# Sharing the weight-residual (low part) computation between the GpSimd and vector engines during the gated-delta pairs

A Trainium2 kernel in raw Bass, reviewed for correctness before it was run.

## The reference

~~~python
import math
import jax
import jax.numpy as jnp
from jax import lax
import numpy as np
D_MODEL = 2048
BATCH = 1
SEQ = 256
DEPTH = 1
HEAD_DIM = 128
D_MIX = D_MODEL
N_MIX_HEADS = D_MIX // HEAD_DIM
RET_HEADS = N_MIX_HEADS // 4
GDN_HEADS = (N_MIX_HEADS - RET_HEADS) // 2
MOBA_HEADS = N_MIX_HEADS - RET_HEADS - GDN_HEADS
RET_W = RET_HEADS * HEAD_DIM
GDN_W = GDN_HEADS * HEAD_DIM
MOBA_W = MOBA_HEADS * HEAD_DIM
IN_WIDTH = 4 * RET_W + 4 * GDN_W + 2 * GDN_HEADS + 4 * MOBA_W
RET_CHUNK = 128
GDN_CHUNK = 64
GDN_CONV = 4
MOBA_BLOCK = 256
MOBA_TOP_K = 3
MOBA_Q_BLOCK = 64
RMS_EPS = 1e-6
kernel_name = 'hymba_style_retention_gdn_moba_block'
def rms_norm(x, w):
    x32 = x.astype(jnp.float32)
    y = x32 * lax.rsqrt(jnp.mean(x32 * x32, axis=-1, keepdims=True) + RMS_EPS)
    return (y * w).astype(x.dtype)
def l2_norm(x):
    x32 = x.astype(jnp.float32)
    return (x32 * lax.rsqrt(jnp.sum(x32 * x32, axis=-1, keepdims=True) + RMS_EPS)).astype(x.dtype)
def to_heads(t, n_heads):
    b, s, _ = t.shape
    return t.reshape(b, s, n_heads, -1).transpose(0, 2, 1, 3)
def from_heads(t):
    b, h, s, d = t.shape
    return t.transpose(0, 2, 1, 3).reshape(b, s, h * d)
def causal_depthwise_conv(x, w):
    k, c = w.shape
    return lax.conv_general_dilated(x, w[:, None, :].astype(x.dtype), window_strides=(1,),
                                    padding=[(k - 1, 0)], dimension_numbers=('NWC', 'WIO', 'NWC'),
                                    feature_group_count=c)
def retention(q, k, v):
    in_dtype = v.dtype
    q, k, v = (t.astype(jnp.float32) for t in (q, k, v))
    b, h, s, d = q.shape
    c = RET_CHUNK
    n = s // c
    q = q.reshape(b, h, n, c, d)
    k = k.reshape(b, h, n, c, d)
    v = v.reshape(b, h, n, c, d)
    log_gamma = jnp.log1p(-jnp.exp2(-5.0 - jnp.arange(h, dtype=jnp.float32)))[:, None]
    pos = jnp.arange(c, dtype=jnp.float32)
    diff = pos[:, None] - pos[None, :]
    decay_mat = jnp.where(diff >= 0, jnp.exp(jnp.maximum(diff, 0.0) * log_gamma[:, :, None]), 0.0)
    scores = jnp.einsum('bhncd,bhnsd->bhncs', q, k) * decay_mat[None, :, None]
    intra = jnp.einsum('bhncs,bhnse->bhnce', scores, v)
    k_w = k * jnp.exp((c - 1 - pos) * log_gamma)[None, :, None, :, None]
    kv = jnp.einsum('bhncd,bhnce->nbhde', k_w, v)
    chunk_decay = jnp.exp(c * log_gamma)[:, :, None]
    def step(state, kv_n):
        return state * chunk_decay + kv_n, state
    _, s_prev = lax.scan(step, jnp.zeros((b, h, d, d), jnp.float32), kv)
    q_w = q * jnp.exp((pos + 1.0) * log_gamma)[None, :, None, :, None]
    cross = jnp.einsum('bhncd,nbhde->bhnce', q_w, s_prev)
    return (intra + cross).reshape(b, h, s, d).astype(in_dtype)
def gated_delta_rule(q, k, v, g, beta):
    in_dtype = v.dtype
    q, k, v, g, beta = (t.astype(jnp.float32) for t in (q, k, v, g, beta))
    b, h, s, d = q.shape
    c = GDN_CHUNK
    n = s // c
    q = q.reshape(b, h, n, c, d)
    k = k.reshape(b, h, n, c, d)
    v = v.reshape(b, h, n, c, d)
    g_cum = jnp.cumsum(g.reshape(b, h, n, c), axis=-1)
    beta = beta.reshape(b, h, n, c)
    causal = jnp.tril(jnp.ones((c, c), dtype=bool))
    strict = jnp.tril(jnp.ones((c, c), dtype=bool), -1)
    decay = jnp.exp(jnp.where(causal, g_cum[..., :, None] - g_cum[..., None, :], -jnp.inf))
    k_beta = k * beta[..., None]
    m = jnp.where(strict, jnp.einsum('bhncd,bhnsd->bhncs', k_beta, k) * decay, 0.0)
    rhs = jnp.concatenate([k_beta * jnp.exp(g_cum)[..., None], v * beta[..., None]], axis=-1)
    wu = lax.linalg.triangular_solve(m + jnp.eye(c, dtype=jnp.float32), rhs, left_side=True,
                                     lower=True, unit_diagonal=True)
    w, u = wu[..., :d], wu[..., d:]
    qk = jnp.einsum('bhncd,bhnsd->bhncs', q, k) * decay
    q_g = q * jnp.exp(g_cum)[..., None]
    g_last = g_cum[..., -1]
    k_g = k * jnp.exp(g_last[..., None] - g_cum)[..., None]
    def step(state, inp):
        q_n, k_n, w_n, u_n, qk_n, gl_n = inp
        v_new = u_n - jnp.einsum('bhcd,bhde->bhce', w_n, state)
        o = jnp.einsum('bhcd,bhde->bhce', q_n, state) + jnp.einsum('bhcs,bhse->bhce', qk_n, v_new)
        state = state * jnp.exp(gl_n)[..., None, None] + jnp.einsum('bhcd,bhce->bhde', k_n, v_new)
        return state, o
    xs = tuple(jnp.moveaxis(t, 2, 0) for t in (q_g, k_g, w, u, qk, g_last))
    _, o = lax.scan(step, jnp.zeros((b, h, d, d), jnp.float32), xs)
    return jnp.moveaxis(o, 0, 2).reshape(b, h, s, d).astype(in_dtype)
def moba_attention(q, k, v):
    b, h, s, d = q.shape
    n_blocks = -(-s // MOBA_BLOCK)
    s_pad = n_blocks * MOBA_BLOCK
    pad = ((0, 0), (0, 0), (0, s_pad - s), (0, 0))
    q, k, v = jnp.pad(q, pad), jnp.pad(k, pad), jnp.pad(v, pad)
    k_blocks = k.reshape(b, h, n_blocks, MOBA_BLOCK, d)
    v_blocks = v.reshape(b, h, n_blocks, MOBA_BLOCK, d)
    k_mean = jnp.mean(k_blocks.astype(jnp.float32), axis=3)
    k_sel = min(MOBA_TOP_K, n_blocks)
    scale = d ** -0.5
    slopes = jnp.exp2(-8.0 * jnp.arange(1, h + 1, dtype=jnp.float32) / h)
    bi = jnp.arange(b)[:, None, None, None]
    hi = jnp.arange(h)[None, :, None, None]
    blk_off = jnp.arange(MOBA_BLOCK)
    def one_query_block(i):
        start = i * MOBA_Q_BLOCK
        own = start // MOBA_BLOCK
        qc = lax.dynamic_slice_in_dim(q, start, MOBA_Q_BLOCK, axis=2)
        qpos = start + jnp.arange(MOBA_Q_BLOCK)
        gate = jnp.einsum('bhqd,bhnd->bhqn', qc.astype(jnp.float32), k_mean)
        gate = jnp.where(jnp.arange(n_blocks) < own, gate, -jnp.inf)
        gval, gidx = lax.top_k(gate, k_sel)
        sel_ok = jnp.isfinite(gval)
        k_g = k_blocks[bi, hi, gidx]
        kpos = gidx[..., None] * MOBA_BLOCK + blk_off
        dist_sel = (qpos[None, None, :, None, None] - kpos).astype(jnp.float32)
        s_sel = (jnp.einsum('bhqd,bhqjsd->bhqjs', qc, k_g).astype(jnp.float32) * scale
                 - slopes[None, :, None, None, None] * dist_sel)
        s_sel = jnp.where(sel_ok[..., None], s_sel, -jnp.inf)
        own_k = lax.dynamic_slice_in_dim(k, own * MOBA_BLOCK, MOBA_BLOCK, axis=2)
        own_v = lax.dynamic_slice_in_dim(v, own * MOBA_BLOCK, MOBA_BLOCK, axis=2)
        own_pos = own * MOBA_BLOCK + blk_off
        dist_own = (qpos[:, None] - own_pos[None, :]).astype(jnp.float32)
        s_own = (jnp.einsum('bhqd,bhsd->bhqs', qc, own_k).astype(jnp.float32) * scale
                 - slopes[:, None, None] * dist_own)
        s_own = jnp.where(own_pos[None, :] <= qpos[:, None], s_own, -jnp.inf)
        logits = jnp.concatenate([s_sel.reshape(b, h, MOBA_Q_BLOCK, k_sel * MOBA_BLOCK), s_own], axis=-1)
        p = jax.nn.softmax(logits, axis=-1)
        p_sel = p[..., :k_sel * MOBA_BLOCK].reshape(b, h, MOBA_Q_BLOCK, k_sel, MOBA_BLOCK)
        p_own = p[..., k_sel * MOBA_BLOCK:]
        v_g = v_blocks[bi, hi, gidx]
        o = jnp.einsum('bhqjs,bhqjsd->bhqd', p_sel, v_g) + jnp.einsum('bhqs,bhsd->bhqd', p_own, own_v)
        return o.astype(q.dtype)
    out = lax.map(one_query_block, jnp.arange(s_pad // MOBA_Q_BLOCK))
    out = jnp.moveaxis(out, 0, 2).reshape(b, h, s_pad, d)
    return out[:, :, :s]
def hybrid_layer(x, norm_w, w_in, conv_w, a_log, dt_bias, ret_norm_w, gdn_norm_w, q_norm_w, k_norm_w, w_out):
    h = rms_norm(x, norm_w)
    proj = jnp.einsum('btd,de->bte', h, w_in)
    sizes = (RET_W,) * 4 + (3 * GDN_W, GDN_W, GDN_HEADS, GDN_HEADS) + (MOBA_W,) * 4
    offsets = [int(o) for o in np.cumsum(sizes)[:-1]]
    rq, rk, rv, rg, gqkv, gz, ga, gb, mq, mk, mv, mz = jnp.split(proj, offsets, axis=-1)
    o_ret = retention(to_heads(rq, RET_HEADS), to_heads(rk, RET_HEADS) * HEAD_DIM ** -0.5,
                      to_heads(rv, RET_HEADS))
    y_ret = from_heads(rms_norm(o_ret, ret_norm_w[:, None, :])) * jax.nn.silu(rg)
    qkv = jax.nn.silu(causal_depthwise_conv(gqkv, conv_w))
    gq, gk, gv = jnp.split(qkv, 3, axis=-1)
    gq = l2_norm(to_heads(gq, GDN_HEADS)) * HEAD_DIM ** -0.5
    gk = l2_norm(to_heads(gk, GDN_HEADS))
    gv = to_heads(gv, GDN_HEADS)
    beta = jax.nn.sigmoid(gb.astype(jnp.float32)).transpose(0, 2, 1)
    g = (-jnp.exp(a_log.astype(jnp.float32))
         * jax.nn.softplus(ga.astype(jnp.float32) + dt_bias.astype(jnp.float32))).transpose(0, 2, 1)
    o_gdn = gated_delta_rule(gq, gk, gv, g, beta)
    y_gdn = from_heads(rms_norm(o_gdn, gdn_norm_w)) * jax.nn.silu(gz)
    mq = rms_norm(to_heads(mq, MOBA_HEADS), q_norm_w)
    mk = rms_norm(to_heads(mk, MOBA_HEADS), k_norm_w)
    o_moba = moba_attention(mq, mk, to_heads(mv, MOBA_HEADS))
    y_moba = from_heads(o_moba) * jax.nn.silu(mz)
    y = jnp.concatenate([y_ret, y_gdn, y_moba], axis=-1)
    return x + jnp.einsum('bte,ed->btd', y, w_out).astype(x.dtype)
def setup_inputs(seed: int = 0) -> dict:
    key = jax.random.key(seed)
    ks = jax.random.split(key, 12)
    f32 = jnp.float32
    x = jax.random.normal(ks[0], (BATCH, SEQ, D_MODEL), f32)
    norm_w = 1.0 + 0.02 * jax.random.normal(ks[1], (DEPTH, D_MODEL), f32)
    w_in = jax.random.normal(ks[2], (DEPTH, D_MODEL, IN_WIDTH), f32) * D_MODEL ** -0.5
    conv_w = jax.random.normal(ks[3], (DEPTH, GDN_CONV, 3 * GDN_W), f32) * GDN_CONV ** -0.5
    a_log = jnp.log(jax.random.uniform(ks[4], (DEPTH, GDN_HEADS), f32, minval=1.0, maxval=16.0))
    dt = jnp.exp(jax.random.uniform(ks[5], (DEPTH, GDN_HEADS), f32,
                                    minval=math.log(1e-3), maxval=math.log(0.1)))
    dt_bias = dt + jnp.log(-jnp.expm1(-dt))
    ret_norm_w = 1.0 + 0.02 * jax.random.normal(ks[6], (DEPTH, RET_HEADS, HEAD_DIM), f32)
    gdn_norm_w = 1.0 + 0.02 * jax.random.normal(ks[7], (DEPTH, HEAD_DIM), f32)
    q_norm_w = 1.0 + 0.02 * jax.random.normal(ks[8], (DEPTH, HEAD_DIM), f32)
    k_norm_w = 1.0 + 0.02 * jax.random.normal(ks[9], (DEPTH, HEAD_DIM), f32)
    w_out = jax.random.normal(ks[10], (DEPTH, D_MIX, D_MODEL), f32) * D_MIX ** -0.5
    return {'x': x, 'norm_w': norm_w, 'w_in': w_in, 'conv_w': conv_w, 'a_log': a_log,
            'dt_bias': dt_bias, 'ret_norm_w': ret_norm_w, 'gdn_norm_w': gdn_norm_w,
            'q_norm_w': q_norm_w, 'k_norm_w': k_norm_w, 'w_out': w_out}
def reference(x, norm_w, w_in, conv_w, a_log, dt_bias, ret_norm_w, gdn_norm_w, q_norm_w, k_norm_w, w_out):
    for layer in range(DEPTH):
        x = hybrid_layer(x, norm_w[layer], w_in[layer], conv_w[layer], a_log[layer], dt_bias[layer],
                         ret_norm_w[layer], gdn_norm_w[layer], q_norm_w[layer], k_norm_w[layer],
                         w_out[layer])
    return x
_drawn_inputs = setup_inputs
def setup_inputs(seed=0):
    import zlib
    import numpy as np
    out = dict(_drawn_inputs(seed))
    spreads = {}
    factors = {'norm_w': 3.392, 'ret_norm_w': 8.0, 'gdn_norm_w': 8.0, 'q_norm_w': 8.0, 'k_norm_w': 8.0}
    for name, (base, spread) in spreads.items():
        noise = np.random.default_rng([zlib.crc32(name.encode()), seed]).standard_normal(out[name].shape)
        drawn = base * np.exp(spread * noise) if base else spread * noise
        out[name] = jnp.asarray(drawn.astype(out[name].dtype))
    for name, factor in factors.items():
        out[name] = (out[name] * factor).astype(out[name].dtype)
    return out
~~~

## The kernel before

This version passed the check below.

Parts that the change does not touch are left out, as marked.

~~~python
from contextlib import ExitStack
import numpy as np
import concourse.bass as bass
from concourse import mybir
F32 = mybir.dt.float32
F32R = mybir.dt.float32r
ALU = mybir.AluOpType
ACT = mybir.ActivationFunctionType
AX = mybir.AxisListType
P = 128
D = 2048
T = 256
C = T // P
KC = D // P
RET, GDN, MOBA = 4, 6, 6
RET_COL = 0
GDN_COL = 4 * RET * P
AB_COL = GDN_COL + 4 * GDN * P
MOBA_COL = AB_COL + 2 * GDN
AB = 2 * GDN
EPS = 1e-6
SCALE = float(P) ** -0.5
CONV = 4
PAD = CONV - 1
TK = 2
TPH = KC // TK
UPT = 4 * TK
HEADS = RET + GDN + MOBA
GROUPS = HEADS + D // 512
NRAW, NSPLIT, LEAD = 8, 4, 3
TILES = GROUPS * TPH
PAIRS = [("gdn", 0), ("gdn", 1), ("gdn", 2), ("ret", 0), ("ret", 1), ("moba", 0), ("moba", 1), ("moba", 2)]
Y_BLOCK = {"ret": 0, "gdn": RET, "moba": RET + GDN}
POOL_LO = (0, 2)
LOW_AT = 4
LEVELS = 7
HALF = P // 2
HALVES = [(0, 0), (2, HALF), (1, 0), (3, HALF), (0, HALF), (2, 0), (1, HALF), (3, 0)]
K_ID, K_UP, K_ONE = 0, P, 2 * P
K_POW = 3 * P
K_FIRST = K_POW + 8
K_LEVEL = K_FIRST
K_DECAY = K_LEVEL + (LEVELS - 2) * HALF
K_DIST = K_DECAY + RET * P
K_FIRST_T = K_DIST + 3 * P
K_STACK = K_FIRST_T + HALF
K_KDEC = K_STACK + HALF
K_QDEC = K_KDEC + RET
K_COLS = K_QDEC + RET
R_NORM = 0
R_CONV = R_NORM + KC
R_RET = R_CONV + CONV * 3 * GDN
R_GDN = R_RET + RET
R_Q = R_GDN + 1
R_K = R_Q + 1
R_ROWS = R_K + 1
START = -14
U_GDN = {"gram": START, "ktr": 12, "vtok": 36, "t5": 60, "x6": 64, "y6": 68, "v0": 72, "s1": 77, "ks": 81, "v1": 86, "o": 91,
         "tr": 109}
for _l in range(1, LEVELS - 1):
    U_GDN[f"x{_l}"] = 12 * _l - 8
    U_GDN[f"y{_l}"] = 12 * _l - 4
U_FIRST = 100
LATE = 8
U_RET = {"gram": START + 2, "s1": -4, "qs": 4, "o": 4, "tr": 24}
U_MOBA = {"nrm": START + 2, "bc": 2, "score": 8, "pt": 26, "o": 34}
def constants():
    t = np.zeros((P, K_COLS), np.float64)
    p, c = np.arange(P)[:, None], np.arange(P)[None, :]
    t[:, K_ID:K_ID + P] = p == c
    t[:, K_UP:K_UP + P] = p <= c
    t[:, K_ONE:K_ONE + P] = 1
    c2 = np.arange(HALF)[None, :]
    for l in range(1, LEVELS - 1):
        b = 2 ** l
        t[:, K_LEVEL + (l - 1) * HALF:K_LEVEL + l * HALF] = ((p // b) % 2 == 1) & (c2 // b == p % HALF // b - 1)
    for h in range(RET):
        lg = np.log1p(-2.0 ** (-5.0 - h))
        t[:, K_DECAY + h * P:K_DECAY + (h + 1) * P] = np.where(c >= p, np.exp(np.maximum(c - p, 0) * lg), 0) * SCALE
        t[:, K_KDEC + h] = np.exp((P - 1 - np.arange(P)) * lg) * SCALE
        t[:, K_QDEC + h] = np.exp((np.arange(P) + 1) * lg)
    t[:, K_FIRST_T:K_FIRST_T + HALF] = np.where((c2 % 2 == 1) & (p % HALF == c2 - 1), -1, 0)
    t[:, K_STACK:K_STACK + HALF] = p % HALF == c2
    s = np.arange(2 * P)[None, :]
    t[:, K_DIST:K_DIST + P] = np.where(c <= p, c - p, -1e30)
    t[:, K_DIST + P:K_DIST + 3 * P] = np.where(s <= p + P, s - p - P, -1e30)
    t[:, K_POW:K_POW + 8] = -0.5
    return t.astype(np.float32)
def layer(nc, x, norm_w, w_in, conv_w, a_log, dt_bias, ret_norm_w, gdn_norm_w, q_norm_w, k_norm_w, w_out,
          table, out):
    ctx = ExitStack()
    with ctx:
        def sb(name, shape, dt=F32):
            return ctx.enter_context(nc.sbuf_tensor(name, shape, dt))
        sems = {}
        def S(name):
            if name not in sems:
                sems[name] = ctx.enter_context(nc.semaphore(name))
            return sems[name]
        w_raw = sb("w_raw", [P, NRAW, TK * 512])
        w_hi = sb("w_hi", [P, NSPLIT, TK * 512], F32R)
        w_lo = sb("w_lo", [P, NSPLIT, TK * 512], F32R)
        hT = sb("hT", [P, KC, 2, T], F32R)
        yT = sb("yT", [P, KC, 2, T], F32R)
        cst = sb("cst", [P, K_COLS])
        prow = sb("prow", [R_ROWS, P])
        pcol = sb("pcol", [P, R_ROWS])
        raw = sb("raw", [P, 2, 4, PAD + T])
        cv = sb("cv", [P, 2 * 3 * T])
        th = sb("th", [P, 2 * 3 * T])
        kq = sb("kq", [P, 2, C, 2, P])
        sq = sb("sq", [P, 2, C, 2, P])
        vT = sb("vT", [P, 2, T])
        zg = sb("zg", [P, 2, 2, T])
        dd = sb("dd", [P, 4, P])
        ee = sb("ee", [P, 4, P])
        er = sb("er", [P, 4, P])
        mT = sb("mT", [P, 4, P])
        aT = sb("aT", [P, 4, P])
        vr = sb("vr", [P, 4, P])
        ktok = sb("ktok", [P, 2, P])
        gm = sb("gm", [P, 4, HALF])
        gs = sb("gs", [P, 4, HALF])
        gt = sb("gt", [P, 4, P])
        xs = sb("xs", [P, 4, HALF])
        sq_o = sb("sq_o", [P, P])
        v0 = sb("v0", [P, 2, P])
        v0s = sb("v0s", [P, 2, P])
        v1 = sb("v1", [P, 2, P])
        st = sb("st", [P, 2, P])
        os_ = sb("os", [P, 2, C, P])
        on = sb("on", [P, 2, C, P])
        yf = sb("yf", [P, 2, T])
        ab = sb("ab", [P, 16, C, GDN])
# ... lines 135 to 138 left out
        pj = [ctx.enter_context(nc.psum_tensor(f"pj{s}", [P, 512], F32)) for s in range(4)]
        mx_all = ctx.enter_context(nc.psum_tensor("mx", [P, 4, 512], F32))
# ... lines 141 to 165 left out
        def place(t, r):
            g, q = t // TPH, t % TPH
            if g == 0:
                return r // TK, q * TK + r % TK
            return q // 2, q % 2 * UPT + r
        def block_of(tile, g, s, r):
            if g == 0:
# ... lines 173 to 176 left out
        def lo_count(n, vec):
            v = sum(q < n for q in POOL_LO)
            return n - v if vec else v
        def wait_lo(eng, n):
            if n not in POOL_LO:
                eng.wait_ge(S("lo_vec"), lo_count(n + 1, True))
            else:
                eng.wait_ge(S("lo_pool"), lo_count(n + 1, False))
        def wait_used(eng, n):
            g, q = n // TPH, n % TPH
            if g == 0 and q < TPH - 1:
                eng.wait_ge(S("tile_used"), q + 1)
            elif g < HEADS and (g == 0 or q % 2):
                eng.wait_ge(S("proj_done"), 4 * g + q // 2 + 1)
            elif g < HEADS:
                eng.wait_ge(S("tile_used"), TPH - 1 + (g - 1) * TPH // 2 + q // 2 + 1)
            elif q < TPH - 1:
                eng.wait_ge(S("tile_used"), TPH - 1 + (HEADS - 1) * TPH // 2 + (TPH - 1) * (g - HEADS) + q + 1)
            else:
                eng.wait_ge(S("out_psum"), 2 * (g + 1 - HEADS))
        def finished(v):
# ... lines 198 to 200 left out
            if g == 0:
                return (0, (rest - 57) // 2) if rest >= 57 and rest % 2 else None
            return (g, rest // 16) if rest % 16 == 15 else None
        def conv_at(h, i):
            at = (3 * h + i) * T
            return cv[:, at:at + T]
        def low_part(eng, n, name):
            eng.wait_ge(S("hi_done"), n + 1)
            eng.tensor_tensor(w_lo[:, n % NSPLIT, :], w_raw[:, n % NRAW, :],
# ... lines 210 to 212 left out
        def _(sp):
# ... lines 214 to 216 left out
            def load(n):
                group, q = n // TPH, n % TPH
                rows = slice(q * TK * P, (q + 1) * TK * P)
                if n >= NRAW:
# ... lines 221 to 224 left out
                if group < HEADS:
                    kind, j = PAIRS[group // 2]
                    heads = {"gdn": GDN, "ret": RET, "moba": MOBA}[kind]
                    col = {"gdn": GDN_COL, "ret": RET_COL, "moba": MOBA_COL}[kind]
                    h = 2 * j + group % 2
                    if group == 0:
# ... lines 231 to 235 left out
                    else:
                        s = q // 2
                        rows = slice(q % 2 * UPT * P, (q % 2 + 1) * UPT * P)
                        src = w_in[0, rows, col + (s * heads + h) * P:col + (s * heads + h + 1) * P].rearrange("(k p) c -> p k c", p=P)
                        dst = w_raw[:, n % NRAW, :].rearrange("p (k c) -> p k c", k=UPT)
                        for k in range(0, UPT, UPT // TK):
                            sp.dma_start(dst[:, k:k + UPT // TK], src[:, k:k + UPT // TK]).then_inc(S(f"w_in{n % NRAW}"), 16)
                else:
                    g = group - HEADS
# ... lines 245 to 247 left out
            def load_x(n):
# ... lines 249 to 251 left out
                sp.dma_start(cv[:, (n % 3) * 512:(n % 3 + 1) * 512],
                             x[0, c * P:(c + 1) * P, g * 512:(g + 1) * 512]).then_inc(S(f"xr_in{n % 3}"), 16)
            for n in range(TILES):
                load(n)
                group = n // TPH - 1 - HEADS
                if group >= 0 and n % TPH == 3:
                    load_x(2 * group)
                    load_x(2 * group + 1)
# ... lines 260 to 273 left out
        def _(act):
# ... lines 275 to 280 left out
            def raw_free(g, s):
                p, h = g // 2, g % 2
                if p == 0:
                    return
                kind, j = PAIRS[p - 1]
                if s == 3:
                    act.wait_ge(S("zg"), p)
                elif kind == "gdn":
                    act.wait_ge(S("conv_v" if s == 2 else "conv_kq"), 2 * j + h + 1)
                elif kind == "ret":
                    act.wait_ge(S("o_psum" if s == 0 else "r_vtok"), p if s == 0 else j + 1)
                else:
# ... lines 293 to 297 left out
            def first_tap(g, s):
                p, h = g // 2, g % 2
                j = PAIRS[p][1]
                act.wait_ge(S("evac"), 4 * g + s + 1)
                if j and s < 2:
                    act.wait_ge(S("silu_kq"), 4 * (j - 1) + 2 * h + 2)
                elif j:
# ... lines 305 to 307 left out
            def send(n):
                g, c = n // 2, n % 2
                act.wait_ge(S("out_ready"), n + 1)
                act.dma_start(out[0, c * P:(c + 1) * P, g * 512:(g + 1) * 512],
                              sq[:, n % 2].rearrange("p c k t -> p (c k t)")).then_inc(S(f"out_sent{n % 2}"), 16)
            pos = [0]
            def advance(u):
                for v in range(pos[0], min(u, 64 * GROUPS)):
                    if finished(v):
                        g, s = finished(v)
                        evacuate(g, s)
                        if 0 < g < GDN and s < 3:
                            first_tap(g, s)
                    if v % UPT == 0 and v // UPT + LEAD < TILES:
                        high_part(v // UPT + LEAD)
                    if v > 64 * HEADS and v % 64 == 0:
                        send(2 * (v // 64 - HEADS) - 2)
                        send(2 * (v // 64 - HEADS) - 1)
                pos[0] = max(pos[0], u)
            act.wait_ge(S("x0_in"), 16)
            act.activation(junk_a,
# ... lines 329 to 333 left out
            for k in range(KC):
# ... lines 335 to 337 left out
                if k == 1 or k == 3:
                    high_part(k // 2 + 1)
                if k % 2 and k >= 5:
                    advance(UPT * (k // 2 - 1))
            act.wait_ge(S("wab_in"), 16)
            act.activation(wab_hi[:, :, :], wab[:, :, :], ACT.Copy).then_inc(S("wab_hi_done"), 1)
# ... lines 344 to 386 left out
            def mix_gdn(p, j, base):
                U = {k: base + v for k, v in U_GDN.items()}
# ... lines 389 to 391 left out
                act.activation(th3[:, :, 2], cv3[:, :, 2], ACT.Tanh, scale=0.5).then_inc(S("tanh_v"), 1)
                advance(max(U["x1"], 128 * (p + 1) + 1))
                gate_tanh(p)
                advance(U["ktr"] + 2)
# ... lines 396 to 418 left out
                for h in range(2):
                    act.activation(v0[:, h, :], mx[3][:, h * P:(h + 1) * P], ACT.Copy,
                                   scale=sm[:, 124 + 2 * h:125 + 2 * h]).then_inc(S("v0"), 1)
                advance(U["s1"] + 1)
                act.wait_ge(S("s1_psum"), j + 1)
                act.activation(st[:, :, :], mx[1][:, 0:2 * P].rearrange("p (h c) -> p h c", h=2), ACT.Copy).then_inc(S("st"), 1)
                advance(U["v1"])
                act.wait_ge(S("v1_psum"), j + 1)
                for h in range(2):
                    act.activation(v1[:, h, :], mx[1][:, (2 + h) * P:(3 + h) * P], ACT.Copy,
                                   scale=sm[:, 125 + 2 * h:126 + 2 * h]).then_inc(S("v1"), 1)
                advance(U["o"] + 1)
                act.wait_ge(S("o_psum"), p + 1)
                act.activation(os_[:, :, :, :], mx[2][:, :].rearrange("p (h c e) -> p h c e", h=2, c=C), ACT.Copy).then_inc(S("os"), 1)
                squares(p)
                if more:
                    square_first(j + 1)
                    advance(base + 103)
                    tanh_kq(j + 1, 1)
                    square_second(j + 1)
                advance(U["tr"] + 4)
                split_y(p, Y_BLOCK["gdn"] + 2 * j)
            def squares(p):
                act.wait_ge(S("os_full"), p + 1)
                for n in range(4):
                    act.wait_ge(S("os_sq"), 4 * p + n) if 4 * p + n else None
                    act.activation(sq_o[:, :], os_[:, n // 2, n % 2, :], ACT.Square,
                                   accum_out=sm[:, 48 + n:49 + n]).then_inc(S("os_sq"), 1)
            def mix_ret(p, j, base):
                U = {k: base + v for k, v in U_RET.items()}
                advance(U["gram"] + 2)
                act.wait_ge(S("r_vtok"), j + 1)
                act.activation(vr[:, :, :], four(mx[1][:, :]), ACT.Copy).then_inc(S("r_vr"), 1)
                for h in range(2):
                    act.activation(ktok[:, h, :], mx[2][:, h * P:(h + 1) * P], ACT.Copy,
                                   scale=cst[:, K_KDEC + 2 * j + h:K_KDEC + 2 * j + h + 1]).then_inc(S("r_ktok"), 1)
                advance(U["s1"])
                act.wait_ge(S("r_s1_psum"), j + 1)
                act.activation(st[:, :, :], mx[3][:, 0:2 * P].rearrange("p (h c) -> p h c", h=2), ACT.Copy).then_inc(S("r_st"), 1)
                advance(base + 1)
                gate_tanh(p)
                advance(U["o"] + 2)
                act.wait_ge(S("o_psum"), p + 1)
                act.activation(os_[:, :, :, :], mx[2][:, :].rearrange("p (h c e) -> p h c e", h=2, c=C), ACT.Copy).then_inc(S("os"), 1)
                squares(p)
                advance(U["tr"])
                split_y(p, Y_BLOCK["ret"] + 2 * j)
            def mix_moba(p, j, base):
                U = {k: base + v for k, v in U_MOBA.items()}
                lg = th[:, 0:6 * P].rearrange("p (h c) -> p h c", h=2)
                pr = th[:, 6 * P:12 * P].rearrange("p (h c) -> p h c", h=2)
                advance(U["nrm"])
                for h in range(2):
                    act.wait_ge(S("m_tr"), 2 * j + h + 1)
                    act.activation(sq[:, h].rearrange("p c k t -> p (c k t)"), mx[(3, 2)[h]][:, :], ACT.Square).then_inc(S("m_sq"), 1)
                act.wait_ge(S("m_vtok"), j + 1)
                act.activation(vr[:, :, :], four(mx[1][:, :]), ACT.Copy).then_inc(S("m_vr"), 1)
                advance(base + 1)
                gate_tanh(p)
                advance(U["score"])
                act.wait_ge(S("score"), j + 1)
                for h in range(2):
                    for c in range(C):
                        a, b = (0, P) if c == 0 else (P, 3 * P)
                        act.activation(lg[:, h, a:b], mx[(0, 3)[h]][:, a:b], ACT.Copy,
                                       scale=sm[:, 64 + 4 * h + c:65 + 4 * h + c]).then_inc(S("m_lg"), 1)
                for n in range(4):
                    h, c = n // 2, n % 2
                    a, b = (0, P) if c == 0 else (P, 3 * P)
                    act.wait_ge(S("m_max"), 4 * j + n + 1)
                    act.activation(pr[:, h, a:b], lg[:, h, a:b], ACT.Exp, bias=sm[:, 72 + n:73 + n],
                                   accum_out=sm[:, 76 + n:77 + n]).then_inc(S("m_exp"), 1)
                advance(U["pt"])
                act.wait_ge(S("pt_psum"), 2 * j + 1)
                act.activation(kq[:, 0].rearrange("p c k t -> p (c k t)")[:, 0:3 * P], mx[2][:, 0:3 * P], ACT.Copy).then_inc(S("pt_a"), 1)
                advance(U["o"])
                split_y(p, Y_BLOCK["moba"] + 2 * j)
            tanh_kq(0, 0)
            advance(U_FIRST + 4)
            decay_exp(0)
            square_first(0)
            tanh_kq(0, 1)
            square_second(0)
            for p, (kind, j) in enumerate(PAIRS):
                {"gdn": mix_gdn, "ret": mix_ret, "moba": mix_moba}[kind](p, j, 128 * (p + 1) + (LATE if p == 0 else 0))
            advance(64 * GROUPS)
            send(6)
            send(7)
            act.wait_ge(S("out_sent0"), 64)
            act.wait_ge(S("out_sent1"), 64)
        @block.gpsimd
        def _(pool):
            def power(dst, src, n):
                return pool.tensor_tensor(sm[:, dst:dst + n], sm[:, src:src + n], cst[:, K_POW:K_POW + n], ALU.pow)
            pool.memset(raw[:, :, :, 0:PAD], 0.0).then_inc(S("pad_zero"), 1)
            pool.memset(gt[:, :, :], 0.0).then_inc(S("wide_zero"), 1)
            pool.wait_ge(S("cst_in"), 16)
            pool.wait_ge(S("ms_done"), 1)
            power(6, 4, 2).then_inc(S("rstd_done"), 1)
            for n in POOL_LO:
                low_part(pool, n, "lo_pool")
            def split_y(p, y0):
                pool.wait_ge(S("y_hi"), p + 1)
                pool.tensor_tensor(yT[:, y0:y0 + 2, 1, :], yf[:, :, :], yT[:, y0:y0 + 2, 0, :].bitcast(F32),
                                   ALU.subtract).then_inc(S("y_lo"), 1)
            def rms_power(p):
                pool.wait_ge(S("o_ms"), p + 1)
                power(56, 52, 4).then_inc(S("o_pow"), 1)
            def mix_gdn(p, j):
                pool.wait_ge(S("g_nk"), j + 1)
                power(32, 24, 4).then_inc(S("g_pow"), 1)
                pool.wait_ge(S("g_norm"), j + 1)
                power(36, 28, 4).then_inc(S("g_pow"), 1)
                rms_power(p)
                split_y(p, Y_BLOCK["gdn"] + 2 * j)
            def mix_ret(p, j):
                rms_power(p)
                split_y(p, Y_BLOCK["ret"] + 2 * j)
            def mix_moba(p, j):
                pool.wait_ge(S("m_norm"), j + 1)
                power(64, 80, 8).then_inc(S("m_pow"), 1)
                split_y(p, Y_BLOCK["moba"] + 2 * j)
            for p, (kind, j) in enumerate(PAIRS):
                {"gdn": mix_gdn, "ret": mix_ret, "moba": mix_moba}[kind](p, j)
        @block.vector
        def _(dve):
            pos = [0]
            def residual(n):
                g, c = n // 2, n % 2
                dve.wait_ge(S("out_psum"), n + 1)
                dve.wait_ge(S(f"xr_in{n % 3}"), 16 * (n // 3 + 1))
                if n >= 2:
                    dve.wait_ge(S(f"out_sent{n % 2}"), 16 * (n // 2))
                dve.tensor_tensor(sq[:, n % 2].rearrange("p c k t -> p (c k t)"), pj[n % 4][:, :],
                                  cv[:, (n % 3) * 512:(n % 3 + 1) * 512], ALU.add).then_inc(S("out_ready"), 1)
            def advance(u):
                for v in range(pos[0], min(u, 64 * GROUPS)):
                    n = v // UPT + LEAD
                    if v % UPT == LOW_AT and n < TILES:
                        low_part(dve, n, "lo_vec")
                    if v > 64 * HEADS and v % 64 == 0:
                        residual(2 * (v // 64 - HEADS) - 2)
                        residual(2 * (v // 64 - HEADS) - 1)
                pos[0] = max(pos[0], u)
            for c in range(C):
                dve.wait_ge(S(f"x{c}_in"), 16)
                if c:
                    dve.wait_ge(S("ss_vec"), c)
                dve.scalar_tensor_tensor(junk_v, x_sb[:, c, 1024:], 1.0, x_sb[:, c, 1024:], ALU.mult, ALU.mult,
                                         accum_out=sm[:, 2 * c + 1:2 * c + 2]).then_inc(S("ss_vec"), 1)
            dve.wait_ge(S("ss_vec"), C)
            dve.wait_ge(S("ss_act"), C)
            halves = sm[:, 0:4].rearrange("p (c h) -> p c h", h=2)
            dve.tensor_tensor(sm[:, 8:10], halves[:, :, 0], halves[:, :, 1], ALU.add).then_inc(S("ss2"), 1)
            dve.wait_ge(S("ss2"), 1)
            dve.tensor_scalar(sm[:, 4:6], sm[:, 8:10], 1.0 / D, EPS, ALU.mult, ALU.add).then_inc(S("ms_done"), 1)
            dve.wait_ge(S("norm_psum"), 1)
            dve.tensor_copy(pcol[:, 0:KC], mx[3][:, 0:KC]).then_inc(S("norm_cols"), 1)
            dve.wait_ge(S("rstd_psum"), 1)
            dve.tensor_copy(rstd_row, mx[3][:, 0:T]).then_inc(S("rstd_row"), 1)
            dve.wait_ge(S("rstd_row"), 1)
            def norm_two(b):
                dve.wait_ge(S("hT_psum"), b + 1)
                if b >= 6:
                    dve.wait_ge(S("h_hi"), 2 * (b - 6) + 2)
                    dve.wait_ge(S("h_lo"), 2 * (b - 6) + 2)
                dve.tensor_tensor(h_tmp(2 * b, 2).rearrange("p (k t) -> p k t", k=2),
                                  (pj + mx)[b][:, :].rearrange("p (k t) -> p k t", k=2),
                                  rstd_row.unsqueeze(1).broadcast_to([P, 2, T]), ALU.mult).then_inc(S("h_tmp"), 1)
            norm_two(0)
            norm_two(1)
            for k in range(KC):
                dve.wait_ge(S("h_hi"), k + 1)
                dve.scalar_tensor_tensor(hT[:, k, 1, :], h_tmp(k), pcol[:, R_NORM + k:R_NORM + k + 1],
                                         hT[:, k, 0, :].bitcast(F32), ALU.mult, ALU.subtract).then_inc(S("h_lo"), 1)
                if k == 1:
                    low_part(dve, 1, "lo_vec")
                if k % 2 and k // 2 + 2 < KC // 2:
                    norm_two(k // 2 + 2)
                if k % 2:
                    advance(UPT * (k // 2))
            dve.wait_ge(S("wab_hi_done"), 1)
            dve.tensor_tensor(wab_lo[:, :, :], wab[:, :, :], wab_hi[:, :, :].bitcast(F32), ALU.subtract).then_inc(S("wab_lo_done"), 1)
            advance(66)
            conv_step = [0]
            th3, cv3 = (b[:, :].rearrange("p (h s t) -> p h s t", h=2, s=3) for b in (th, cv))
            def conv(j, h, s):
                dst = conv_at(h, {0: 1, 1: 0, 2: 2}[s])
                dve.wait_ge(S("tap"), 6 * j + 3 * h + s + 1)
                for k in range(1, CONV):
                    tap = pcol[:, R_CONV + k * 3 * GDN + s * GDN + 2 * j + h:][:, 0:1]
                    if k > 1:
                        conv_step[0] += 1
                        ins.then_inc(S("conv_step"), 1)
                        dve.wait_ge(S("conv_step"), conv_step[0])
                    ins = dve.scalar_tensor_tensor(dst, raw[:, h, s, k:k + T], tap, dst, ALU.mult, ALU.add)
                ins.then_inc(S(("conv_q", "conv_kq", "conv_v")[s]), 1)
            dve.wait_ge(S("params_psum"), 1)
            dve.tensor_copy(pcol[:, KC:], mx[2][:, KC:R_ROWS]).then_inc(S("param_cols"), 1)
            dve.wait_ge(S("param_cols"), 1)
            dve.wait_ge(S("cst_in"), 16)
            dve.wait_ge(S("cst_in2"), 16)
            for sec in range(3):
                conv(0, 0, sec)
            steps = [0]
            def link(ins):
                steps[0] += 1
                ins.then_inc(S("ab_step"), 1)
                dve.wait_ge(S("ab_step"), steps[0])
            def over_chunks(ap):
                return ap.unsqueeze(1).broadcast_to([P, C, GDN])
            dve.wait_ge(S("bias_in"), 2 * 16)
            dve.wait_ge(S("tanh_b"), 1)
            link(dve.tensor_tensor(ab[:, A_Z], mx[1][:, 0:2 * AB].rearrange("p (c h) -> p c h", c=C)[:, :, 0:GDN],
                                   over_chunks(bias[:, 1, :]), ALU.add))
            link(dve.tensor_scalar(ab[:, A_T1], ab[:, A_Z], -1.0, None, ALU.mult))
            dve.tensor_tensor(ab[:, A_T1], ab[:, A_Z], ab[:, A_T1], ALU.min).then_inc(S("negabs_z"), 1)
            dve.wait_ge(S("exp_z"), 1)
            dve.tensor_scalar(ab[:, A_U], ab[:, A_E], 1.0, None, ALU.add).then_inc(S("one_plus"), 1)
            dve.wait_ge(S("one_plus"), 1)
            link(dve.tensor_scalar(ab[:, A_T2], ab[:, A_U], 1.0, None, ALU.subtract))
            link(dve.tensor_tensor(ab[:, A_T2], ab[:, A_E], ab[:, A_T2], ALU.subtract))
            link(dve.reciprocal(ab[:, A_T3], ab[:, A_U]))
            link(dve.tensor_tensor(ab[:, A_T2], ab[:, A_T2], ab[:, A_T3], ALU.mult))
            dve.wait_ge(S("ln_u"), 1)
            link(dve.tensor_tensor(ab[:, A_T2], ab[:, A_T2], ab[:, A_L], ALU.add))
            link(dve.scalar_tensor_tensor(ab[:, A_T2], ab[:, A_Z], 0.0, ab[:, A_T2], ALU.max, ALU.add))
            dve.wait_ge(S("expa_done"), 1)
            link(dve.tensor_tensor(ab[:, A_T2], ab[:, A_T2], over_chunks(sm[:, 16:16 + GDN]), ALU.mult))
            dve.tensor_scalar(ab[:, A_G], ab[:, A_T2], -1.0, None, ALU.mult).then_inc(S("g_done"), 1)
            dve.wait_ge(S("tanh_b"), 1)
            dve.tensor_scalar(ab[:, A_BETA], ab[:, A_TB], 0.5, 0.5, ALU.mult, ALU.add).then_inc(S("beta_done"), 1)
            advance(90)
            dve.wait_ge(S("cum_psum"), 1)
            link(dve.tensor_copy(ab[:, A_GC], mx[1][:, 0:C * GDN].rearrange("p (c h) -> p c h", c=C)))
            link(dve.tensor_scalar(ab[:, A_NGC], ab[:, A_GC], -1.0, None, ALU.mult))
            dve.tensor_tensor(ab[:, A_T2, 0, :], mx[1][:, C * GDN:(C + 1) * GDN], ab[:, A_GC, 0, :], ALU.subtract).then_inc(S("gc_done"), 1)
            dve.wait_ge(S("egc_done"), 2)
            link(dve.tensor_scalar(ab[:, A_NEGC], ab[:, A_EGC], -1.0, None, ALU.mult))
# ... lines 658 to 660 left out
            def gate(p):
                dve.wait_ge(S("tanh_z"), p + 1)
                dve.scalar_tensor_tensor(zg[:, p % 2, :, :], zg[:, p % 2, :, :], 1.0, raw[:, :, 3, PAD:], ALU.add, ALU.mult).then_inc(S("zg"), 1)
            def mean_square(p, gdn):
                dve.wait_ge(S("os_sq"), 4 * p + 4)
                if gdn:
                    dve.tensor_tensor(sm[:, 104:108], sm[:, 48:52], sm[:, 112:116], ALU.mult).then_inc(S("o_ms0"), 1)
                    dve.wait_ge(S("o_ms0"), p + 1)
                    dve.tensor_scalar(sm[:, 52:56], sm[:, 104:108], EPS, None, ALU.add).then_inc(S("o_ms"), 1)
                else:
                    dve.tensor_scalar(sm[:, 52:56], sm[:, 48:52], 1.0 / P, EPS, ALU.mult, ALU.add).then_inc(S("o_ms"), 1)
            def norm_out(p, gdn):
                dve.wait_ge(S("o_pow"), p + 1)
                if gdn:
                    dve.tensor_tensor(sm[:, 60:64], sm[:, 56:60], sm[:, 108:112], ALU.mult).then_inc(S("o_fac"), 1)
                else:
# ... lines 677 to 694 left out
            def mix_gdn(p, j, base):
                U = {k: base + v for k, v in U_GDN.items()}
# ... lines 697 to 735 left out
                for l in range(1, LEVELS):
# ... lines 737 to 741 left out
                    else:
                        dve.tensor_copy(two_banks(xs[HALF:P, :, :]), solve_psum(0)[HALF:P]).then_inc(S("xs"), 1)
                    if l == 2 and more:
                        conv(j + 1, 0, 0)
                    elif l == 5 and more:
                        conv(j + 1, 0, 2)
                    else:
# ... lines 749 to 816 left out
            def mix_ret(p, j, base):
                U = {k: base + v for k, v in U_RET.items()}
# ... lines 819 to 836 left out
            def mix_moba(p, j, base):
                U = {k: base + v for k, v in U_MOBA.items()}
# ... lines 839 to 852 left out
                for h in range(2):
# ... lines 854 to 858 left out
                    for c in range(C):
                        a, b = (0, P) if c == 0 else (P, 3 * P)
                        n = 2 * h + c
                        dve.tensor_reduce(sm[:, 72 + n:73 + n], lg[:, h, a:b], AX.X, ALU.max, negate=True).then_inc(S("m_max"), 1)
                for h in range(2):
                    dve.wait_ge(S("m_exp"), 4 * j + 2 * h + 2)
# ... lines 865 to 885 left out
            silu_kq(0, 1)
            for p, (kind, j) in enumerate(PAIRS):
                {"gdn": mix_gdn, "ret": mix_ret, "moba": mix_moba}[kind](p, j, 128 * (p + 1) + (LATE if p == 0 else 0))
            advance(64 * GROUPS)
            residual(6)
            residual(7)
        @block.tensor
        def _(pe):
            pos = [0]
            def unit(v):
                g, t = v // 64, v // UPT
                n, r = t, v % UPT
                if r == 0:
                    wait_lo(pe, n)
                if g < HEADS:
                    s, kc = place(t, r)
                    first, last = kc == 0, kc == KC - 1
                    if first and g < 2:
                        pe.wait_ge(S("h_tmp"), s + 1)
                    if first and g:
                        pe.wait_ge(S("evac"), 4 * (g - 1) + s + 1)
                    if g == 0 and s == 0:
                        pe.wait_ge(S("h_hi"), kc + 1)
                    high, low = (block_of(w[:, n % NSPLIT, :], g, s, r) for w in (w_hi, w_lo))
                    pe.matmul(pj[s][:, 0:T], high, hT[:, kc, 0, :], start=first, stop=False)
                    if g == 0 and s == 0:
                        pe.wait_ge(S("h_lo"), kc + 1)
                    pe.matmul(pj[s][:, 0:T], high, hT[:, kc, 1, :], start=False, stop=False)
# ... lines 914 to 916 left out
                else:
                    hi = w_hi[:, n % NSPLIT, :].rearrange("p (k c) -> p k c", k=TK)
                    lo = w_lo[:, n % NSPLIT, :].rearrange("p (k c) -> p k c", k=TK)
                    k, c, half = r // 4, r // 2 % 2, r % 2
                    kc = (t % TPH) * TK + k
                    first, last = kc == 0, kc == KC - 1
                    bank = pj[(2 * (g - HEADS) + c) % 4]
                    if first and half == 0:
                        if g < HEADS + 2:
                            pe.wait_ge(S("evac"), 4 * (HEADS - 1) + 2 * (g - HEADS) + c + 1)
                        else:
                            pe.wait_ge(S("out_ready"), 2 * (g - HEADS - 2) + c + 1)
                    if kc % 2 == 0 and half == 0 and c == 0 and g == HEADS:
                        block_ready(kc // 2)
                    tok = slice(c * P, (c + 1) * P)
                    if half == 0:
                        ins = pe.matmul(bank[:, :], yT[:, kc, 0, tok], hi[:, k, :], start=first, stop=False)
                    else:
                        pe.matmul(bank[:, :], yT[:, kc, 1, tok], hi[:, k, :], start=False, stop=False)
                        ins = pe.matmul(bank[:, :], yT[:, kc, 0, tok], lo[:, k, :], start=False, stop=last)
                        if last:
                            ins.then_inc(S("out_psum"), 1)
                if r == UPT - 1 and not last:
                    ins.then_inc(S("tile_used"), 1)
            def block_ready(b):
                order = {"ret": 3, "gdn": 0, "moba": 5}
                kind = "ret" if b < 2 else "gdn" if b < 5 else "moba"
                p = order[kind] + b - {"ret": 0, "gdn": 2, "moba": 5}[kind]
                pe.wait_ge(S("y_lo"), p + 1)
            def stream(u):
                for v in range(pos[0], min(u, 64 * GROUPS)):
                    unit(v)
                pos[0] = max(pos[0], u)
            def x_blocks(b, c):
                for k in range(2 * b, 2 * b + 2):
# ... lines 952 to 997 left out
            def mix_gdn(p, j, base):
                U = {k: base + v for k, v in U_GDN.items()}
# ... lines 1000 to 1016 left out
                for l in range(1, LEVELS):
# ... lines 1018 to 1048 left out
                    if l == 3:
# ... lines 1050 to 1055 left out
                        ins.then_inc(S("vtok"), 1)
                    if l == 4 and j + 1 < GDN // 2:
                        pe.wait_ge(S("g_norm"), j + 1)
                        decay_rows(j + 1)
# ... lines 1060 to 1104 left out
            def mix_ret(p, j, base):
                U = {k: base + v for k, v in U_RET.items()}
# ... lines 1107 to 1136 left out
            def mix_moba(p, j, base):
                U = {k: base + v for k, v in U_MOBA.items()}
# ... lines 1139 to 1179 left out
            decay_rows(0)
            for p, (kind, j) in enumerate(PAIRS):
                {"gdn": mix_gdn, "ret": mix_ret, "moba": mix_moba}[kind](p, j, 128 * (p + 1) + (LATE if p == 0 else 0))
            stream(64 * GROUPS)
_INS = ['x', 'norm_w', 'w_in', 'conv_w', 'a_log', 'dt_bias', 'ret_norm_w', 'gdn_norm_w', 'q_norm_w', 'k_norm_w',
        'w_out']
def kernel(**inputs):
# ... lines 1187 to 1192 left out
    for name in _INS:
        a = _np.ascontiguousarray(inputs[name])
        arrays[f"in_{name}_dram"] = a
        args.append(nc.dram_tensor(f"in_{name}_dram", a.shape, _mybir.dt.from_np(a.dtype), kind="ExternalInput").ap())
    arrays["table_dram"] = constants()
    args.append(nc.dram_tensor("table_dram", (P, K_COLS), F32, kind="ExternalInput").ap())
    args.append(nc.dram_tensor("out_0_dram", (1, T, D), F32, kind="ExternalOutput").ap())
# ... lines 1200 to 1203 left out
~~~

## The change

Each weight tile is split into a rounded high part and a residual low part, and until now the vector engine computed nearly all the residuals. The change gives every fourth tile from 9 to 61 to GpSimd, which is otherwise mostly idle while the three gated-delta pairs run. GpSimd gets its own `advance`, which places these subtractions between its small power operations at stream positions that follow the other engines. The vector engine skips those tiles, and the shared counting helpers derive both semaphores' targets from `POOL_LO`.

~~~diff
--- before.py
+++ after.py
@@ -30,9 +30,9 @@
 NRAW, NSPLIT, LEAD = 8, 4, 3
 TILES = GROUPS * TPH
 PAIRS = [("gdn", 0), ("gdn", 1), ("gdn", 2), ("ret", 0), ("ret", 1), ("moba", 0), ("moba", 1), ("moba", 2)]
 Y_BLOCK = {"ret": 0, "gdn": RET, "moba": RET + GDN}
-POOL_LO = (0, 2)
+POOL_LO = (0, 2) + tuple(range(TPH + 1, 8 * TPH, 4))
 LOW_AT = 4
 LEVELS = 7
 HALF = P // 2
 HALVES = [(0, 0), (2, HALF), (1, 0), (3, HALF), (0, HALF), (2, 0), (1, HALF), (3, 0)]
@@ -515,32 +515,44 @@
             pool.wait_ge(S("cst_in"), 16)
             pool.wait_ge(S("ms_done"), 1)
             power(6, 4, 2).then_inc(S("rstd_done"), 1)
             for n in POOL_LO:
-                low_part(pool, n, "lo_pool")
+                if n < LEAD:
+                    low_part(pool, n, "lo_pool")
+            pos = [0]
+            def advance(u):
+                for v in range(pos[0], u):
+                    n = v // UPT + LEAD
+                    if v % UPT == 0 and n in POOL_LO:
+                        low_part(pool, n, "lo_pool")
+                pos[0] = max(pos[0], u)
             def split_y(p, y0):
                 pool.wait_ge(S("y_hi"), p + 1)
                 pool.tensor_tensor(yT[:, y0:y0 + 2, 1, :], yf[:, :, :], yT[:, y0:y0 + 2, 0, :].bitcast(F32),
                                    ALU.subtract).then_inc(S("y_lo"), 1)
             def rms_power(p):
                 pool.wait_ge(S("o_ms"), p + 1)
                 power(56, 52, 4).then_inc(S("o_pow"), 1)
-            def mix_gdn(p, j):
+            def mix_gdn(p, j, base):
+                advance(base - 12)
                 pool.wait_ge(S("g_nk"), j + 1)
                 power(32, 24, 4).then_inc(S("g_pow"), 1)
+                advance(base + 30)
                 pool.wait_ge(S("g_norm"), j + 1)
                 power(36, 28, 4).then_inc(S("g_pow"), 1)
+                advance(base + 94)
                 rms_power(p)
+                advance(base + 110)
                 split_y(p, Y_BLOCK["gdn"] + 2 * j)
-            def mix_ret(p, j):
+            def mix_ret(p, j, base):
                 rms_power(p)
                 split_y(p, Y_BLOCK["ret"] + 2 * j)
-            def mix_moba(p, j):
+            def mix_moba(p, j, base):
                 pool.wait_ge(S("m_norm"), j + 1)
                 power(64, 80, 8).then_inc(S("m_pow"), 1)
                 split_y(p, Y_BLOCK["moba"] + 2 * j)
             for p, (kind, j) in enumerate(PAIRS):
-                {"gdn": mix_gdn, "ret": mix_ret, "moba": mix_moba}[kind](p, j)
+                {"gdn": mix_gdn, "ret": mix_ret, "moba": mix_moba}[kind](p, j, 128 * (p + 1) + (LATE if p == 0 else 0))
         @block.vector
         def _(dve):
             pos = [0]
             def residual(n):
@@ -553,9 +565,9 @@
                                   cv[:, (n % 3) * 512:(n % 3 + 1) * 512], ALU.add).then_inc(S("out_ready"), 1)
             def advance(u):
                 for v in range(pos[0], min(u, 64 * GROUPS)):
                     n = v // UPT + LEAD
-                    if v % UPT == LOW_AT and n < TILES:
+                    if v % UPT == LOW_AT and n < TILES and n not in POOL_LO:
                         low_part(dve, n, "lo_vec")
                     if v > 64 * HEADS and v % 64 == 0:
                         residual(2 * (v // 64 - HEADS) - 2)
                         residual(2 * (v // 64 - HEADS) - 1)
~~~

## The check

The check is the build for the chip, then a run in the instruction-level simulator with its race detector on. The run must end, and the outputs must be finite and agree with the reference within bounds. The ways it can end:

A. it passes
B. a data race: two accesses to the same memory (SBUF, PSUM or DRAM) that nothing orders, a PSUM bank conflict among them
C. a semaphore race: a wait that different increments can meet, or an increment or clear that is not ordered with a wait and can change what the wait sees
D. deadlock or hang: instructions wait on each other for ever, whether the build finds the cycle, the simulator stops, or the run times out
E. NaN or inf turns up in an output or on the way
F. wrong values: finite, but they differ from the reference by more than the check allows
G. a read of memory that was never written or still holds another tile's data, or an access out of bounds
H. the build refuses the kernel: no space, an operand or instruction that the hardware rules do not allow, or a check of the builder such as low-precision accumulation
I. the chip stops the program with an error

## The review, before the run

**Tile sets and counts.** `TPH` is 8, so `POOL_LO` becomes 0, 2, 9, 13, …, 61. Tiles 0 and 2 still run up front under `if n < LEAD`. The new `advance` starts at n = 3, so no tile runs twice.
- Pair 0 (base 136): `advance(124)` gives 9, 13, 17; 166 gives 21; 230 gives 25, 29; 246 gives 33.
- Pair 1 (base 256): 244 adds nothing; 286 gives 37; 350 gives 41, 45; 366 adds nothing.
- Pair 2 (base 384): 372 gives 49; 414 gives 53; 478 gives 57, 61.

All 14 are issued in ascending order, so retention and MoBA need no `advance`. The vector engine skips exactly these through `n not in POOL_LO`. `lo_count` ranks a tile within its own engine's list, which matches issue order. For example, tile 9 waits `lo_pool` ≥ 3 and tile 10 waits `lo_vec` ≥ 8. Each semaphore has one incrementing engine.

**Buffers.** The new tiles all use slot 1 of `w_hi` and `w_lo`, and slots 1 and 5 of `w_raw`.
- `low_part` waits `hi_done` ≥ n+1. ScalarE's high part for n should already have waited for tile n−4 through `wait_used`, and PE entered n−4 only after its `wait_lo` for tile n−4. That orders the pool's `w_lo` write after PE's reads, and orders the `w_hi` overwrite after the pool's read.
- The handovers from tile 5 (vector) to 9 (pool) and from 61 (pool) to 65 (vector) use the same chain.
- The `w_raw` reload wait is not shown. It already had to cover pool tiles 0 and 2, and the helpers are general.

**Operand legality and numerics.** GpSimd already ran this `tensor_tensor` with this output dtype for tiles 0 and 2. It touches SBUF only, and the arithmetic is unchanged. No new allocation and no unwritten read appear.

**Deadlock, the real risk.** GpSimd runs in order, so its power operations now stand behind `hi_done` waits. ScalarE issues high part n at v = 8(n−3), after PE has finished tile n−4.

*First `g_pow`.*
- Pair 0 needs high part 17 at v = 112. ScalarE has advanced only to 104 before `mix_gdn`. Its v-section tanh covers both heads, and group 1's section 2 finishes only at unit 111, so an advance past that must precede its wait for the v convolution. The next visible one is 140.
- PE's gram stands at 122, so PE can finish tile 13 first. The residuals it needs up to tile 12 fall at v ≤ 76, covered by the vector engine's `advance(90)`.
- For pairs 1 and 2, tiles 33 and 49 are at 240 and 368. ScalarE's `advance(U["tr"] + 4)` reaches 249 and 369 before the `split_y` that GpSimd awaited already.

*Second `g_pow`.* Tiles 21, 37 and 53 fall at offsets 8, 16 and 16 from base. This is safe if the vector engine does not consume this power before PE passes offset 16. The visible uses of factors 108:116 are in the output normalisation after offset 91. PE's own visible `g_norm` wait is at level 4, in pairs 0 and 1. The exact `g_pow` wait is in omitted lines.

*`o_pow`.* The last tiles ahead of it are at offsets 72, 80 and 80, and ScalarE passes them by `advance(U["v1"])` at 86, before `squares`. Tile 33 comes after `rms_power`, so it cannot hold it.

*PE side.* Tiles 21, 25, 33, 37 and 41 are needed at v = 168, 200, 264, 296 and 328. These come after the `g_nk`, `g_norm` or `o_ms` events that release GpSimd, with at least 24 units to spare past each tile's high part.

**Least trust:** `advance(base + 30)` before the `g_norm` wait, because the vector engine's matching `g_pow` wait is not visible.

A 0.80, B 0.04, C 0.01, D 0.11, E 0.01, F 0.01, G 0.01, H 0.01, I 0.00

Forecast: A

## The result

The version passed the check. It also gave the right result on a Trainium2 chip.

## An earlier try

An earlier version of this change failed with a data race:

~~~text
RaceCondition: Single-core race (core 0)
WRITE(w_lo) without proper synchronization with prior op WRITE(w_lo) which is DVE instruction #38, but this WRITE is only synchronized with DVE instructions through #31.
Prior Instruction I-1776 : DVE TensorTensor wait:S[hi_done]>=10 out=[dt.float32r@w_lo_set+1024:[[4096, 128], [1, 1024]]] in=[dt.float32@w_raw_set+1024:[[8192, 128], [1, 1024]], dt.float32@w_hi_set+1024:[[4096, 128], [1, 1024]]] op=AluOpType.subtract  update:S[lo_vec]++1
Current Instruction I-1621 :  PL TensorTensor wait:S[hi_done]>=10 out=[dt.float32r@w_lo_set+1024:[[4096, 128], [1, 1024]]] in=[dt.float32@w_raw_set+1024:[[8192, 128], [1, 1024]], dt.float32@w_hi_set+1024:[[4096, 128], [1, 1024]]] op=AluOpType.subtract  update:S[lo_pool]++1
~~~

From that version to this one:

~~~diff
--- before.py
+++ after.py
@@ -560,19 +560,19 @@
                 dve.wait_ge(S("out_psum"), n + 1)
                 dve.wait_ge(S(f"xr_in{n % 3}"), 16 * (n // 3 + 1))
                 if n >= 2:
                     dve.wait_ge(S(f"out_sent{n % 2}"), 16 * (n // 2))
                 dve.tensor_tensor(sq[:, n % 2].rearrange("p c k t -> p (c k t)"), pj[n % 4][:, :],
                                   cv[:, (n % 3) * 512:(n % 3 + 1) * 512], ALU.add).then_inc(S("out_ready"), 1)
             def advance(u):
                 for v in range(pos[0], min(u, 64 * GROUPS)):
                     n = v // UPT + LEAD
-                    if v % UPT == LOW_AT and n < TILES:
+                    if v % UPT == LOW_AT and n < TILES and n not in POOL_LO:
                         low_part(dve, n, "lo_vec")
                     if v > 64 * HEADS and v % 64 == 0:
                         residual(2 * (v // 64 - HEADS) - 2)
                         residual(2 * (v // 64 - HEADS) - 1)
                 pos[0] = max(pos[0], u)
             for c in range(C):
                 dve.wait_ge(S(f"x{c}_in"), 16)
                 if c:
                     dve.wait_ge(S("ss_vec"), c)
~~~

## Which parts matter

Each of these was run through the same check:

- the change without its part at lines 34 to 34 (from `POOL_LO = (0, 2)`) of the kernel before: passed the check

## Why

**One writer per tile.** The front loop is filtered by `if n < LEAD:`, so only tiles 0 and 2 run there. The new GpSimd `advance` computes `n = v // UPT + LEAD`, so it starts at 3. Its calls issue 9, 13, 17 / 21 / 25, 29 / 33 for the first pair, 37 / 41, 45 for the second and 49 / 53 / 57, 61 for the third. That is all 14 new tiles, once each and in ascending order. The vector engine skips the same tiles through `n not in POOL_LO`.

The earlier try decides this place. It differed from the passing version only in lacking that condition. The report shows a vector write and a GpSimd write of `w_lo_set+1024`, both with `wait:S[hi_done]>=10`. The wait `n + 1` makes this tile 9, and 9 % 4 = 1 gives the slot. One semaphore released both engines and nothing ordered one after the other.

**Counts.** `lo_count` splits n tiles by membership in `POOL_LO`, so it is right only if each engine does exactly its own set. Tile 9 waits for `lo_pool` ≥ 3 (tiles 0, 2, 9). Tile 10 waits for `lo_vec` ≥ 8 (1, 3 to 8, 10). With the vector engine also doing tile 9, its eighth increment would come from tile 9, and TensorE could read tile 10's low part too soon. The report names only the two writes, so this second effect is not shown.

**Slot handover.** GpSimd writes a slot that the vector engine filled before it (5 to 9) and hands it back later (61 to 65). `low_part` begins with `eng.wait_ge(S("hi_done"), n + 1)`. If ScalarE's high part waits for the old tile through `wait_used`, TensorE's reads of the old low part are finished before the new write. The body of `high_part` and the `w_raw` reload wait are left out. The clean race-detector run supports them, but the lines cannot be quoted.

**Place in GpSimd's order.** GpSimd is one in-order stream, so every low part delays the powers behind it, and every power's wait delays the low parts behind it. In the first pair, tile 25 is issued by `advance(base + 94)`, ahead of `rms_power(p)`. TensorE needs tile 25 at unit 200, which is base + 64, while `o` stands at base + 91.

Suppose that `advance` stood after `rms_power(p)`. TensorE's wait for tile 25 would come first in its own order, before the `o` product, if it streams to the unit that `U_GDN` names. GpSimd would be waiting for `o_ms`, which needs the squares, which need `o_psum`. GpSimd would hold tile 25 back and neither could move (not run).

In the other direction, dropping `if n < LEAD:` would put all the tiles ahead of every pair's powers. GpSimd would wait for the high part of tile 61, ScalarE's progress to it passes through pair 0, and that pair's normalisation needs `o_pow` (not run).

**Arithmetic.** The subtraction is the one GpSimd already did for tiles 0 and 2, so the values do not depend on which engine does it beyond what the earlier passing version already used.

**What stays open.** The run with `POOL_LO` back at `(0, 2)` passed, but there `advance` finds no tile and the exclusion removes none. It shows the rest is harmless alone and tests no placement. The exact vector waits on `g_pow` are left out, so that `advance(base + 30)` does not deadlock is known only from the pass, which shows no margin. No run shows how far the positions could move, or whether the kernel became faster.

## On a chip

This version also gave the right result on a Trainium2 chip, so correctness there rests on that run. Speed is open: the Trainium skill's page "SBUF — State Buffer" says that a vector instruction with two SBUF inputs and a GpSimd instruction that reads SBUF contend for a shared port, and the second to start waits. Both engines' low parts are of that kind, and no timing is shown.

## The review in hindsight

The forecast of A was right. The deciding step was counting each `advance` call's tiles and then checking `lo_count` against them: "tile 9 waits `lo_pool` ≥ 3 and tile 10 waits `lo_vec` ≥ 8". It also found the line that the earlier try lacked: "The vector engine skips exactly these through `n not in POOL_LO`."

Two real but small weaknesses remain. The review did not say what the exclusion protects, namely that without it two engines write one `w_lo` slot on the same `hi_done` value. Its least trust in `advance(base + 30)` was fair, since the matching wait is in left-out lines; the pass clears that place without showing its margin.

On the TensorE side it listed only tiles 21, 25, 33, 37 and 41. Tiles 53 and 57 stand at the same offsets from their base as 37 and 41 (base + 40 and base + 72), so the list serves for them too. Tile 49 differs and was not worked through there: GpSimd issues it behind the second pair's `split_y`, so it needs that pair's `y_hi` before TensorE can pass unit 392, while `tr` stands at 365. Its remarks on the `w_raw` reload and the `g_pow` wait were rightly marked as resting on lines that are left out, and the one on the high-part wait was hedged with "should".

## What to carry to other kernels

When part of a loop's work moves to another engine, check that the old engine skips exactly the items the new one takes. A wait that both share, such as `hi_done` here, releases both and orders neither, and the earlier try failed with a data race for that reason. If wait targets are computed from the membership list, list each engine's items in issue order and compare them with the counts. A run with the list put back shows that the rest is harmless, not that the new positions are right.
